# A change to a kernel

A Trainium2 kernel in raw Bass. Each change is traced through the code before it is run; then its result is given, and at the end why.

## The inputs

From the reference program:

~~~python
D_MODEL = 1024
BATCH = 1
SEQ = 256
DEPTH = 2
HEAD_DIM = 64
BLOCK = 128
A_Q_HEADS = 8
A_KV_HEADS = 2
A_WINDOW = 128
B_Q_HEADS = 8
B_KV_HEADS = 2
CMP_LEN = 32
CMP_STRIDE = 16
CMP_HIDDEN = 128
SLC_LEN = 64
N_SLC = 16
N_LOCAL_SLC = 2
B_WINDOW = 512
D_FF = 2816
CONV_WIDTH = 3
ROPE_THETA = 10000.0
EPS = 1e-6
TINY = 1e-30
A_WIDTH = A_Q_HEADS * HEAD_DIM
A_KV_WIDTH = A_KV_HEADS * HEAD_DIM
B_WIDTH = B_Q_HEADS * HEAD_DIM
B_KV_WIDTH = B_KV_HEADS * HEAD_DIM
N_NSA_GATES = 3 * B_Q_HEADS
IN_SIZES = (A_WIDTH, A_KV_WIDTH, A_KV_WIDTH,
            B_WIDTH, B_KV_WIDTH, B_KV_WIDTH, B_KV_WIDTH, B_KV_WIDTH, B_KV_WIDTH, B_KV_WIDTH,
            N_NSA_GATES, D_MODEL, D_MODEL)
IN_COLS = sum(IN_SIZES)
MIX_WIDTH = D_MODEL
ATTN_HEADS = 8
ATTN_HEAD_DIM = 64
ATTN_DIM = ATTN_HEADS * ATTN_HEAD_DIM
CONV_DIM = D_MODEL // 4
POOL_WINDOWS = (2, 4, 8, 16)
N_POOL_GROUPS = len(POOL_WINDOWS)
POOL_DIM = D_MODEL // 4
POOL_GD = POOL_DIM // N_POOL_GROUPS
Q_BLOCK = 128
def setup_inputs(seed=0):
    out = dict(first_inputs(seed))
    for name, value in second_inputs(seed + 1).items():
        if name != "x":
            out[name + "_2"] = value
    return out
def setup_inputs(seed=0):
    import zlib
    import numpy as np
    out = dict(_drawn_inputs(seed))
    spreads = {}
    factors = {'cmp_b1': 4.194, 'ffn_conv_b': 3.927, 'pool_scale_2': 4.378}
    for name, (base, spread) in spreads.items():
        noise = np.random.default_rng([zlib.crc32(name.encode()), seed]).standard_normal(out[name].shape)
        drawn = base * np.exp(spread * noise) if base else spread * noise
        out[name] = __import__('jax').numpy.asarray(drawn.astype(out[name].dtype))
    for name, factor in factors.items():
        out[name] = (out[name] * factor).astype(out[name].dtype)
    return out
~~~

## The kernel

This version passes the check below. Parts that the changes do not touch are left out, as marked.

~~~python
from contextlib import ExitStack
import numpy as np
import concourse.bass as bass
from concourse import mybir
F32 = mybir.dt.float32
F32R = mybir.dt.float32r
I32 = mybir.dt.int32
ALU = mybir.AluOpType
ACT = mybir.ActivationFunctionType
AX_X = mybir.AxisListType.X
ds = bass.ds
P = 128
S = 256
D = 1024
KD = D // P
DEPTH = 2
FF = 2816
KF = FF // P
HD = 64
EPS = 1e-6
TINY = 1e-30
NEG = -1e30
SCALE = HD ** -0.5
GATE_COL = 2048
GA_COL = GATE_COL + 24
N_CMP = 15
RING, RAW = 4, 3
CH = 2048
HALF = 512
TWO_PI = 2.0 * np.pi
PI_A = 6.28125
PI_B = float(np.float32(np.round((TWO_PI - PI_A) * 2.0 ** 20) / 2.0 ** 20))
PI_C = float(np.float32(TWO_PI - PI_A - PI_B))
ROUND = 12582912.0
PI_MAX = 3.1415925
Z_MAX = 20.0
CONST = {"ident": 128, "swap": 128, "ntri": 128, "stick": 128, "mask_a": 256, "mask_c": 256, "pair": 24,
# ... lines 38 to 42 left out
CONST_COLS = _n
def host_constants():
    c = np.zeros((P, CONST_COLS), np.float32)
    def put(name, a):
        at, w = CONST_AT[name]
        c[:, at:at + w] = np.asarray(a, np.float32).reshape(P, w)
# ... lines 49 to 67 left out
EARLY = 4
BRANCH = [("mix", 0), ("gate", 4), ("mix", 1), ("gate", 5), ("mix", 2), ("gate", 6), ("gate", 7), ("mix", 3)]
SKEW = 4
RINGP = 5
class Plan:
    def __init__(self):
        self.chunks, self.tiles, self.passes = 0, 0, 0
        self.size, self.free = [], []
        self.one = [self.first_block() for _ in range(DEPTH)]
        self.two = [self.second_block() for _ in range(DEPTH)]
    def wide(self, tiles, size=CH):
        c, t = self.chunks, self.tiles
        self.chunks, self.tiles = c + 1, t + tiles
        self.size.append(size)
        self.free.append(("sum", self.tiles))
        return c, t
    def token_major(self, groups, skew):
        n, c0, base = len(groups), self.chunks, self.passes
        def done(i, th):
            return base + i + 1 + (skew if th and i >= n - skew else 0)
        for i, (_, ks) in enumerate(groups):
            self.size.append(len(ks) * HALF)
            self.free.append(("pass", done(i, 1)))
        self.chunks += n
        self.passes += n + skew
        return dict(c=c0, groups=groups, skew=skew, late=n - skew < n // 2, half=(done(n // 2 - 1, 0), done(n // 2 - 1, 1)),
                    last=(done(n - 1, 0), done(n - 1, 1)))
    def up(self):
        return [self.wide(2) for _ in range(KF)]
    def down(self):
        cuts = [0, 2, 6, 10, 14, 18, 22]
        return self.token_major([(dh, list(range(x, y))) for dh in range(2) for x, y in zip(cuts, cuts[1:])], 3)
    def out(self, order):
        return self.token_major([(dh, list(range(x, x + 4))) for dh in range(2) for x in order], 3)
    def first_block(self):
        p = {"in": [self.wide(2) for _ in range(8)]}
        p["early"], p["cmp"] = [], []
        for j in range(EARLY):
            p["early"].append(self.wide(2))
            if j < 2:
                p["cmp"].append(self.wide(1))
        p["branch"] = [(kind, x, *self.wide(4 if kind == "mix" else 2)) for kind, x in BRANCH]
        p["mix_tile"] = [t for kind, _, _, t in p["branch"] if kind == "mix"]
        p["fill"] = p["mix_tile"][0]
        p["out"], p["up"], p["down"] = self.out((0, 4)), self.up(), self.down()
        return p
    def second_block(self):
        p = {"up": [self.up()], "down": [self.down()]}
        p["in"] = [self.wide(2) for _ in range(10)]
        p["out"] = self.out((4, 0))
        p["up"].append(self.up())
        p["down"].append(self.down())
        return p
PLAN = Plan()
PANELS = [0, 1, 2, 3, 4, 5, 9, 8, 7, 6]
QA, KA, KS, KW, VW, QB, KCB, VCB, VA, VS = 0, 4, 5, 6, 7, 8, 12, 13, 14, 15
PLACE = [QA, QA + 1, QA + 2, QA + 3, KA, VA, QB, QB + 1, QB + 2, QB + 3, KCB, VCB, KS, VS, KW, VW]
ROPE = [0, 1, 2, 3, 4, 6, 7, 8, 9, 12, 14]
VALS = [5, 13, 15]
KEYS = [(4, KA), (12, KS), (14, KW)]
UNITS = [(g, qb, hs) for g in range(2) for qb, hs in
         ((0, [4 * g + r for r in range(4)]), (1, [4 * g, 4 * g + 1]), (1, [4 * g + 2, 4 * g + 3]))]
MAPS = [(u, 0) for u in range(6)] + [(u, b) for u in range(6) for b in (1, 2)]
LAST_MAP = list(range(6)) + [7 + 2 * u for u in range(6)]
def build(nc, a, out):
    ctx = ExitStack()
    top = [(nc.sbuf_base + 31) // 32 * 32]
    def sb(name, shape, dt=F32, at=None):
        size = (int(np.prod(shape[1:])) * 4 + 31) // 32 * 32
        if at is None:
            at = top[0]
            top[0] += size
        return nc.alloc_sbuf_tensor_at(name, list(shape), dt, offset=at), at, at + size
# ... lines 141 to 146 left out
    X = sb("X", [P, 2, D])[0]
    G1 = sb("G1", [P, D])[0]
    G2 = sb("G2", [P, D])[0]
    low, low_at, _ = sb("low", [P, 4, S])
    ns = sb("ns", [P, 2, 8])[0]
# ... lines 152 to 171 left out
    KC = sb("KC", [P, 30])[0]
    VC = sb("VC", [16, 2, HD], at=cq_at)[0]
    H = sb("H", [P, 2, D], at=hsB_at)[0]
    GS = sb("GS", [48, 2 * S], at=hsB_at)[0]
    RH = sb("RH", [P, 2, 16, 60], F32R, at=hsB_at + 8192)[0]
    wg = sb("wg", [P, DEPTH, KD, 24], at=hsB_at + 8192)[0]
    HC = sb("HC", [P, 2, 30], at=hsB_at + 8192 + 7680)[0]
# ... lines 179 to 185 left out
    def ws(name, shape, dt=F32):
        h, _, w[0] = sb(name, shape, dt, at=w[0])
        assert w[0] <= ws_end, (name, w[0], ws_end)
        return h
    U1 = ws("U1", [P, 16, S])
    QR = ws("QR", [P, 4, S])
    KSW = ws("KSW", [P, 3, S])
    rows_at = w[0]
    PB = ws("PB", [P, RINGP, 512])
    PC = sb("PC", [P, 2, 8, 16], at=w[0])[0]
    PT = ws("PT", [P, 2, 512])
    SGE = ws("SGE", [P, 6, S])
    w[0] = ws_at
    SG = ws("SG", [P, 4, S])
    TA = ws("TA", [P, 4, S])
    MX = ws("MX", [P, 2, S])
    MS = ws("MS", [P, KD, 2 * S], F32R)
# ... lines 203 to 205 left out
    SP = ws("SP", [P, 4, 384])
    AB = ws("AB", [P, 4, 384])
    CU = ws("CU", [P, 2, S + 2])
    PS = ws("PS", [P, 5, S + 16])
# ... lines 210 to 216 left out
    PCT = U1[0:16, 8:16, :].rearrange("p (n j) t -> p n (j t)", n=4)
    bank = [ctx.enter_context(nc.psum_tensor(f"bank{n}", [P, 512], F32)) for n in range(8)]
    def C(name):
        at, n = CONST_AT[name]
        return const[:, at:at + n]
    ident = C("ident")
    B1, PSC, CV2 = 0, 4, 8
    def sem(name):
        return ctx.enter_context(nc.semaphore(name))
    landed = [sem(f"landed{n}") for n in range(RAW)]
    whi_ready, wlo_ready = sem("whi_ready"), sem("wlo_ready")
    rows_in, params_in, wg_in, consts_in, ident_in, masks_in = sem("rows_in"), sem("params_in"), sem("wg_in"), sem("consts_in"), sem("ident_in"), sem("masks_in")
    x_in, g1_in, g2_in = [sem("x_in0"), sem("x_in1")], sem("g1_in"), sem("g2_in")
    cleared, angles_ready, tables_ready, params_ready = sem("cleared"), sem("angles_ready"), sem("tables_ready"), sem("params_ready")
    rows_t, rows_out, out_done = sem("rows_t"), sem("rows_out"), sem("out_done")
    act_seq, dve_seq, pool_seq = sem("act_seq"), sem("dve_seq"), sem("pool_seq")
    sum_ready, low_ready, tile_out, pass_done = sem("sum_ready"), sem("low_ready"), sem("tile_out"), sem("pass_done")
    ss_ready, bias_ready, r_ready = sem("ss_ready"), sem("bias_ready"), sem("r_ready")
    yg_ready, x_ready, h_ready, ht_ready = sem("yg_ready"), sem("x_ready"), sem("h_ready"), sem("ht_ready")
    hi_ready, hs_ready = sem("hi_ready"), sem("hs_ready")
    wg_hi, wg_split, gates_part, gates_copied = sem("wg_hi"), sem("wg_split"), sem("gates_part"), sem("gates_copied")
    cur_ready, gain_ready = sem("cur_ready"), sem("gain_ready")
    gates_sum, gates_ready = sem("gates_sum"), sem("gates_ready")
    swap_ready, swap_used = sem("swap_ready"), sem("swap_used")
    cosmul_ready, rope_done, kswap_done = sem("cosmul_ready"), sem("rope_done"), sem("kswap_done")
    vt_ready, vt_out = sem("vt_ready"), sem("vt_out")
    cmp_in, cmp_hi, cmp_rhs, cmp_hid = sem("cmp_in"), sem("cmp_hi"), sem("cmp_rhs"), sem("cmp_hid")
    cmp_kv, cmp_kv_out = sem("cmp_kv"), sem("cmp_kv_out")
    cmp_z, cmp_x, cmp_e, cmp_p = sem("cmp_z"), sem("cmp_x"), sem("cmp_e"), sem("cmp_p")
    cmp_t, cmp_t_out = sem("cmp_t"), sem("cmp_t_out")
    scores_ready, nmax_ready, exp_ready, inv_ready = sem("scores_ready"), sem("nmax_ready"), sem("exp_ready"), sem("inv_ready")
    probs_ready, pt_ready, pt_out, pv_done = sem("probs_ready"), sem("pt_ready"), sem("pt_out"), sem("pv_done")
    o_hi, o_done = sem("o_hi"), sem("o_done")
    sg_ready, mix_ready, mix_hi, mix_split = sem("sg_ready"), sem("mix_ready"), sem("mix_hi"), sem("mix_split")
    c0_ready, conv_ready, act_ready, hid_ready = sem("c0_ready"), sem("conv_ready"), sem("act_ready"), sem("hid_ready")
    z_ready, min_ready, ln_ready, sp_ready = sem("z_ready"), sem("min_ready"), sem("ln_ready"), sem("sp_ready")
    stick_in = sem("stick_in")
# ... lines 254 to 258 left out
    def parts(c):
        return (0, PLAN.size[c] // 2), (PLAN.size[c] // 2, PLAN.size[c])
    def slot_free(eng, c):
        if c >= RING:
            kind, n = PLAN.free[c - RING]
            eng.wait_ge(sum_ready if kind == "sum" else pass_done, n)
    def y_bank(th, dh):
        return bank[4 + 2 * th + dh]
    def half(dh):
        return slice(dh * HALF, dh * HALF + HALF)
    STAGES = [p for l in PLAN.one for p in (l["out"], l["down"])] + \
             [p for l in PLAN.two for p in (l["down"][0], l["out"], l["down"][1])]
    LAST = len(STAGES)
    FACTOR = [1.0] + [1.0, 1.0] * DEPTH + [4.0, 1.0, 4.0] * DEPTH
    def ss_at(n, th, which):
        if n == 0:
            return 2 * th + which - 1
        base = 4 + 8 * (n - 1)
        if STAGES[n - 1]["late"]:
            return base + 4 * th + which + 1
        return base + (th + 1 if which == 0 else 2 + which + (1 if n == LAST else 3) * th)
    def bias_at(n, th, which):
        if n == 0:
            return th + 1
        base = 2 + 4 * (n - 1)
        if STAGES[n - 1]["late"]:
            return base + 2 * th + which + 1
        return base + (th + 1 if which == 0 else 3 + th)
    def r_at(n, th, which):
        return th + 1 if n == 0 else 2 + 4 * (n - 1) + (1 if n == LAST else 2) * th + which + 1
    def x_at(n, th, dh):
        return 4 * (n - 1) + 2 * th + dh + 1
    def h_at(n, th, dh):
        return 4 * n + 2 * th + dh + 1
    def gained_at(n, th):
        return 4 * (n - 1) + (2 + 2 * th if STAGES[n - 1]["late"] else 3 + th)
    THREE = [n != 0 for n in range(LAST)]
    EXTRA = [p["up"][2][1] for p in PLAN.one] + [p["in"][2][1] for p in PLAN.one[1:]] + [p[k][2][1] for p in PLAN.two for k in ("in",)] + \
            [p["up"][f][2][1] for p in PLAN.two for f in range(2)]
    EXTRA = {t + m: 4 + m for t in EXTRA for m in range(2)}
    PLACED = {p["early"][3][1] + m: 2 + m for p in PLAN.one for m in range(2)}
    PLACED.update({p["fill"] + m: 4 + m for p in PLAN.one for m in range(2)})
    def mix_order(x):
        return [(0, 0), (1, 0), (0, 1), (1, 1)] if x == 0 else [(0, 0), (0, 1), (1, 0), (1, 1)]
    def tile_bank(t):
        return bank[EXTRA[t] if t in EXTRA else PLACED.get(t, t % 4)]
    def gate_place(j):
        if j == 3:
            return tm[:, :, :]
        return SGE[:, 2 * j:2 * j + 2, :] if j < EARLY else SG[:, 2 * (j % 2):2 * (j % 2) + 2, :]
    def o_places(o):
        g, qb, hs = UNITS[o % 6]
        j0, nj = 4 * (o // 6) + hs[0] // 2, len(hs) // 2
        src = bank[2 + o % 2][:, 0:nj * P].rearrange("d (j q) -> d j q", q=P)
        return (lambda part: hsB[:, j0:j0 + nj, part * S + qb * P:part * S + qb * P + P]), src
    def score_place(i, x, keys):
        return bank[(4 if i % 2 else 0) + x % 2][:, x // 2 * keys:x // 2 * keys + keys]
    def z_bank(h):
        return bank[(4, 5, 0, 1, 2, 3, 5, 0)[h]]
    def pooled_place(n):
        return bank[7][:, n * S:n * S + S]
    class Seq:
        def __init__(self, eng, s):
            self.eng, self.s, self.n = eng, s, 0
        def link(self, ins):
            self.n += 1
            ins.then_inc(self.s, 1)
            self.eng.wait_ge(self.s, self.n)
    @block.sync
    def _(sp):
        post = [a[nm][l:l + 1, :] for l in range(DEPTH) for nm in ("attn_post_gain", "ffn_post_gain")]
        post += [a["norm_g_2"][l, g:g + 1, :] for l in range(DEPTH) for g in (1, 3, 5)]
        pre = [a[nm][l:l + 1, :] for l in range(DEPTH) for nm in ("attn_pre_gain", "ffn_pre_gain")]
        pre += [a["norm_g_2"][l, g:g + 1, :] for l in range(DEPTH) for g in (0, 2, 4)]
        def load(c, pieces):
            if c >= RAW:
                sp.wait_ge(wlo_ready, 2 * (c - RAW) + 2)
            for dst, src in pieces:
                sp.dma_start(dst, src).then_inc(landed[c % RAW], 16)
        def gain_pre(n):
            if n:
                sp.wait_ge(h_ready, 4 * n)
            sp.dma_start(G2[:, :], pre[n].broadcast_to([P, D])).then_inc(g2_in, 16)
        def gains(n):
            if n > 1:
                sp.wait_ge(yg_ready, 4 * (n - 1))
            sp.dma_start(G1[:, :], post[n - 1].broadcast_to([P, D])).then_inc(g1_in, 16)
            if n < LAST:
                gain_pre(n)
        def panel(c, w_, c0):
            v = w_[:, c0:c0 + 256].rearrange("(k p) n -> p k n", p=P)
            d = raw[:, c % RAW, :].rearrange("p (k n) -> p k n", n=256)
            load(c, [(d[:, x:x + 4], v[:, x:x + 4]) for x in (0, 4)])
        def two(c, views):
            d = raw[:, c % RAW, :].rearrange("p (m k n) -> p m k n", m=2, n=P)
            load(c, [(d[:, m], v_.rearrange("(k p) n -> p k n", p=P)) for m, v_ in enumerate(views)])
        def gate(L, j, c):
            two(c, [a["w_in"][L, :, GA_COL + b * D + j * P:GA_COL + b * D + j * P + P] for b in range(2)])
        def token_major(stage, w_):
            for i, (dh, ks) in enumerate(stage["groups"]):
                c, n = stage["c"] + i, len(ks)
                v = w_[ks[0] * P:(ks[0] + n) * P, half(dh)].rearrange("(k p) n -> p k n", p=P)
                d = raw[:, c % RAW, 0:n * HALF].rearrange("p (k n) -> p k n", n=HALF)
                load(c, [(d[:, x:y], v[:, x:y]) for x, y in ((0, n // 2), (n // 2, n))])
        at = CONST_AT["mask_cmp"][0]
        sp.dma_start(X[:, 0, :], a["x"][0, 0:P, :]).then_inc(x_in[0], 16)
        sp.dma_start(gain0[:, :], pre[0]).then_inc(g2_in, 16)
        sp.dma_start(const[:, 0:P], a["const"][:, 0:P]).then_inc(ident_in, 16)
        for L, p in enumerate(PLAN.one):
            n = 2 * L
            for s, (c, _) in enumerate(p["in"]):
                panel(c, a["w_in"][L], s * 256)
                if c == 0:
                    sp.dma_start(X[:, 1, :], a["x"][0, P:2 * P, :]).then_inc(x_in[1], 16)
                    sp.dma_start(posi[:, :], a["positions"][0:1, :].broadcast_to([P, S])).then_inc(consts_in, 16)
                    sp.dma_start(const[:, at:], a["const"][:, at:]).then_inc(consts_in, 16)
                if c == 1:
                    sp.dma_start(const[:, P:at], a["const"][:, P:at]).then_inc(masks_in, 16)
                if s == 6:
                    gains(n + 1)
# ... lines 379 to 400 left out
            def ffn(f, n_):
                for j, (c, _) in enumerate(p["up"][f]):
                    two(c, [a[nm][L, f, :, j * P:j * P + P] for nm in ("ffn_w_gate_2", "ffn_w_up_2")])
                    if j == 6:
                        gains(n_)
                token_major(p["down"][f], a["ffn_w_down_2"][L, f])
# ... lines 407 to 413 left out
        for th in range(2):
            sp.wait_ge(x_ready, x_at(LAST, th, 1))
            sp.dma_start(out[0, th * P:(th + 1) * P, :], X[:, th, :]).then_inc(out_done, 16)
        sp.wait_ge(out_done, 32)
    @block.scalar
    def _(act):
        seq = Seq(act, act_seq)
        cut, squares = [0], [0]
        def f(out_, in_, func, **kw):
            if func == ACT.Copy:
                return nc.scalar.activation(out_, in_, func, **kw)
            kw.setdefault("bias", 0.0)
            kw.setdefault("scale", 1.0)
            return nc.scalar.activation(out_, in_, func, **kw)
        def split_to(c, part=1):
            while cut[0] < min(2 * c + part + 1, 2 * PLAN.chunks):
                c_, part_ = cut[0] // 2, cut[0] % 2
                cut[0] += 1
                if part_ == 0:
                    act.wait_ge(landed[c_ % RAW], 32 * (c_ // RAW) + 32)
                    slot_free(act, c_)
                x, y = parts(c_)[part_]
                f(whi[c_ % RING][:, x:y], raw[:, c_ % RAW, x:y], ACT.Copy).then_inc(whi_ready, 1)
        def low_copy(t, n=S, scale=1.0):
            act.wait_ge(sum_ready, t + 1)
            if t in EXTRA:
                act.wait_ge(tile_out, t - 3)
            f(low[:, t % 4, 0:n], tile_bank(t)[:, n:2 * n], ACT.Copy, scale=scale).then_inc(low_ready, 1)
        def square(src, th, k):
            q = squares[0]
            squares[0] += 1
            if q >= 2:
                act.wait_ge(ss_ready, q - 1)
            junk = q % 2
            f(low[:, 2 * junk:2 * junk + 2, :].rearrange("p b t -> p (b t)"), src, ACT.Square,
              accum_out=ns[:, th, k:k + 1]).then_inc(ss_ready, 1)
        def first_square(n, th):
            act.wait_ge(pass_done, STAGES[n - 1]["half"][th])
            square(y_bank(th, 0)[:, :], th, 0)
        def rsqrt(n, th, which, factor):
            act.wait_ge(bias_ready, bias_at(n, th, which))
            act.wait_ge(ss_ready, ss_at(n, th, 1 + 2 * which))
            k = 4 * which
            seq.link(f(ns[:, th, k + 3:k + 4], ns[:, th, k + 1:k + 2], ACT.Ln, scale=factor / D, bias=ns[:, th, k + 2:k + 3]))
            f(ns[:, th, k + 3:k + 4], ns[:, th, k + 3:k + 4], ACT.Exp, scale=-0.5).then_inc(r_ready, 1)
        def norm(n, next_c):
            for th in range(2):
                act.wait_ge(pass_done, STAGES[n - 1]["last"][th])
                square(y_bank(th, 1)[:, :], th, 1)
                rsqrt(n, th, 0, FACTOR[n])
                if th:
                    split_to(next_c + 1)
                if n == LAST:
                    continue
                for dh in range(2):
                    act.wait_ge(x_ready, x_at(n, th, dh))
                    square(X[:, th, half(dh)], th, 4 + dh)
                rsqrt(n, th, 1, 1.0)
                if th == 0 and STAGES[n - 1]["late"]:
                    first_square(n, 1)
                split_to(next_c)
                high(n, th)
                if th == 0:
                    split_to(next_c + 1, 0)
        def high(n, th):
            for dh in range(2):
                act.wait_ge(ht_ready, h_at(n, th, dh))
                hT = y_bank(th, dh)[:, :].rearrange("p (k t) -> p k t", t=P)
                f(hsA[:, 4 * dh:4 * dh + 4, th * P:th * P + P], hT, ACT.Copy).then_inc(hi_ready, 1)
        def token_major(n, tiles):
            stage = STAGES[n - 1]
            steps = len(stage["groups"])
            for i in range(steps - stage["skew"] + 1):
                split_to(stage["c"] + i + 3)
                if i == min(steps // 2, steps - stage["skew"]):
                    act.preload_act_table_set("natural_log_exp_and_others")
                    act.wait_ge(tile_out, tiles)
                    first_square(n, 0)
                    if not stage["late"]:
                        first_square(n, 1)
            return stage["c"] + steps - stage["skew"] + 4
        act.preload_act_table_set("natural_log_exp_and_others")
        for th in range(2):
            act.wait_ge(x_in[th], 16)
            for dh in range(2):
                square(X[:, th, half(dh)], th, 4 + dh)
            rsqrt(0, th, 1, 1.0)
            if th == 0:
# ... lines 502 to 509 left out
        f(sinT[:, :], ang[:, 3, :], ACT.Sin)
        f(cosT[:, :], ang[:, 3, :], ACT.Sin, scale=0.5).then_inc(tables_ready, 1)
        for L, p in enumerate(PLAN.one):
            n0, t0 = 2 * L, p["in"][0][1]
            in_cs = [c for c, _ in p["in"]] + [p[k][n][0] for n in range(2) for k in ("early", "cmp")]
            for c in range(12):
# ... lines 516 to 518 left out
                if c in (7, 8):
                    n = c - 7
                    act.wait_ge(cmp_in, 2 * L + n + 1)
                    f(RH[:, n, :, 0:30], PB[:, n, 0:480].rearrange("p (k c) -> p k c", c=30), ACT.Copy).then_inc(cmp_hi, 1)
                if c in (9, 11):
                    low_copy(p["cmp"][c // 2 - 4][1], n=30)
# ... lines 525 to 531 left out
                if c == 3 and L == 0:
                    act.wait_ge(wg_in, 16 * DEPTH)
                    f(wgs[:, :, :, 0:24], wg[:, :, :, :], ACT.Copy).then_inc(wg_hi, 1)
                if c == 4:
                    act.wait_ge(gates_part, L + 1)
                    f(GS[:, :], bank[4][0:48, :], ACT.Copy).then_inc(gates_copied, 1)
                if c == 6:
                    act.wait_ge(gates_sum, L + 1)
# ... lines 540 to 545 left out
                for n, (t, place) in enumerate(KEYS):
                    if t // 2 + 1 == c:
                        act.wait_ge(rope_done, 11 * L + ROPE.index(t) + 1)
                        f(KSW[HD:P, n, :], U1[0:HD, place, :], ACT.Copy)
                        f(KSW[0:HD, n, :], U1[HD:P, place, :], ACT.Copy).then_inc(kswap_done, 1)
                for n, t in enumerate(VALS):
                    if t // 2 + 1 == c:
                        act.wait_ge(vt_ready, 3 * L + n + 1)
                        f(V1[:, n, :, :], bank[5][:, 0:S].rearrange("p (b k) -> p b k", k=P), ACT.Copy).then_inc(vt_out, 1)
                if c in (9, 11):
                    n = c // 2 - 4
# ... lines 557 to 563 left out
            f(KC[:, :], bank[6][:, 0:30], ACT.Copy)
            f(VC[0:N_CMP, :, :], bank[6][0:N_CMP, P:2 * P].rearrange("p (g d) -> p g d", g=2), ACT.Copy).then_inc(cmp_kv_out, 1)
            split_to(p["early"][3][0] + 2)
            low_copy(third + 1)
            act.wait_ge(cmp_x, L + 1)
            f(PC[:, :, :, 0:N_CMP], PC[:, :, :, 0:N_CMP], ACT.Exp, scale=SCALE).then_inc(cmp_e, 1)
            done = len(MAPS) * L
            for i in range(len(MAPS) + SKEW + 3):
                if i in (1, 2):
                    low_copy(fourth + i - 1)
                if i in (2, 3):
                    for n in (2 * i - 4, 2 * i - 3):
                        act.wait_ge(cmp_t, 4 * L + n + 1)
                        f(PCT[0:N_CMP, n, :], bank[6 + n % 2][0:N_CMP, :], ACT.Copy).then_inc(cmp_t_out, 1)
                m = i - SKEW - 2
                if m == len(MAPS) - 1:
                    low_copy(p["fill"])
                if m in LAST_MAP:
                    o = LAST_MAP.index(m)
                    act.wait_ge(pv_done, done + m + 1)
                    dst, src = o_places(o)
                    f(dst(0), src, ACT.Copy).then_inc(o_hi, 1)
                m = i - SKEW
                if m == len(MAPS) + 1:
                    low_copy(p["fill"] + 1)
                    split_to(p["early"][3][0] + 3)
                if 0 <= m < len(MAPS):
                    act.wait_ge(pt_ready, done + m + 1)
                    if m >= 2:
                        act.wait_ge(pv_done, done + m - 1)
                    f(PT[:, m % 2, :], bank[6 + m % 2][:, :], ACT.Copy).then_inc(pt_out, 1)
                if i < len(MAPS):
                    u, br = MAPS[i]
# ... lines 597 to 608 left out
            def sigmoids(j):
                g_ = gate_place(j)
                for n in range(2):
                    f(g_[:, n, :], g_[:, n, :], ACT.Sigmoid).then_inc(sg_ready, 1)
# ... lines 613 to 618 left out
            def mixed_hi(x):
                for m in range(2):
                    j = 2 * x + m
                    act.wait_ge(mix_ready, 8 * L + j + 1)
                    f(MS[:, j, 0:S], MX[:, m, :], ACT.Copy).then_inc(mix_hi, 1)
            for n_, (kind, x, c, t) in enumerate(p["branch"]):
                if kind == "gate" and n_ != 1:
# ... lines 626 to 641 left out
            for j, (c, t) in enumerate(p["up"]):
# ... lines 643 to 650 left out
                for n in range(2):
# ... lines 652 to 655 left out
                    f(CB[:, s, n, :], UB[:, s, n, 2:S + 2], ACT.Identity,
                      scale=convT[:, 2, k:k + 1], bias=convT[:, 3, k:k + 1]).then_inc(c0_ready, 1)
            act.wait_ge(conv_ready, 44 * L + 2 * KF)
            f(CB[:, 1, 0, :], CB[:, 1, 0, :], ACT.Gelu_apprx_tanh).then_inc(act_ready, 1)
            nxt = token_major(n0 + 2, p["up"][-1][1] + 2)
            norm(n0 + 2, nxt)
        for L, p in enumerate(PLAN.two):
# ... lines 663 to 683 left out
            def logs(h):
                s_ = SP[:, h % 4, :]
                act.wait_ge(min_ready, 8 * L + h + 1)
                seq.link(f(s_, s_, ACT.Exp))
                f(s_, s_, ACT.Ln, bias=col[:, 1:2]).then_inc(ln_ready, 1)
            def sticks(h):
                act.wait_ge(cum_ready, 8 * L + h + 1)
                f(AB[:, h % 4, :], z_bank(h)[:, 0:384], ACT.Exp).then_inc(ab_ready, 1)
            def heads_hi(s):
                act.wait_ge(stick_pv, 4 * L + s + 1)
                f(hsA[:, s, 0:S], bank[6 + s % 2][:, 0:S], ACT.Copy).then_inc(stick_hi, 1)
            for n, (c, t) in enumerate(p["in"]):
                if n < 9:
# ... lines 697 to 723 left out
    def _(dve):
# ... lines 725 to 727 left out
        def split_to(c, part=1):
            while cut[0] < min(2 * c + part + 1, 2 * PLAN.chunks):
                c_, part_ = cut[0] // 2, cut[0] % 2
                cut[0] += 1
                dve.wait_ge(whi_ready, cut[0])
                x, y = parts(c_)[part_]
                v.tensor_tensor(wlo[c_ % RING][:, x:y], raw[:, c_ % RAW, x:y], whi[c_ % RING][:, x:y].bitcast(F32), ALU.subtract)\
                    .then_inc(wlo_ready, 1)
        def tile_sum(t, dst, n=S, scale=1.0):
            b = t % 4
            dve.wait_ge(low_ready, t + 1)
            if scale == 1.0:
                v.tensor_tensor(dst, tile_bank(t)[:, 0:n], low[:, b, 0:n], ALU.add).then_inc(tile_out, 1)
            else:
                v.scalar_tensor_tensor(dst, tile_bank(t)[:, 0:n], scale, low[:, b, 0:n], ALU.mult, ALU.add).then_inc(tile_out, 1)
        def bias(n, th, which, factor):
            dve.wait_ge(ss_ready, ss_at(n, th, 2 * which))
            k = 4 * which
            v.tensor_scalar(ns[:, th, k + 2:k + 3], ns[:, th, k:k + 1], factor / D, factor * EPS, ALU.mult, ALU.add).then_inc(bias_ready, 1)
        def gained(n, th, dh):
            v.tensor_tensor(H[:, th, half(dh)], y_bank(th, dh)[:, :], G1[:, half(dh)], ALU.mult).then_inc(yg_ready, 1)
        def first_gains(n, ths):
            dve.wait_ge(g1_in, 16 * n)
            for th in ths:
                dve.wait_ge(ss_ready, ss_at(n, th, 0))
                gained(n, th, 0)
            for th in ths:
                bias(n, th, 0, FACTOR[n])
        def norm(n, next_c):
            for th in range(2):
                dve.wait_ge(ss_ready, ss_at(n, th, 1))
                gained(n, th, 1)
                dve.wait_ge(r_ready, r_at(n, th, 0))
                dve.wait_ge(yg_ready, gained_at(n, th))
                for dh in range(2):
                    v.scalar_tensor_tensor(X[:, th, half(dh)], H[:, th, half(dh)], ns[:, th, 3:4], X[:, th, half(dh)],
                                           ALU.mult, ALU.add).then_inc(x_ready, 1)
                if n == LAST:
                    continue
                dve.wait_ge(x_ready, x_at(n, th, 1))
                bias(n, th, 1, 1.0)
                scaled(n, th)
                if th == 0 and STAGES[n - 1]["late"]:
                    first_gains(n, (1,))
                if th == 0:
                    split_to(next_c, 0)
                lower(n, th)
                if th == 0:
                    split_to(next_c)
            if n < LAST:
                split_to(next_c + 1)
        def scaled(n, th):
            dve.wait_ge(r_ready, r_at(n, th, 1))
            if n:
                dve.wait_ge(g2_in, 16 * n + 16)
            else:
                dve.wait_ge(gain_ready, 1)
            for dh in range(2):
                v.scalar_tensor_tensor(H[:, th, half(dh)], X[:, th, half(dh)], ns[:, th, 7:8],
                                       G2[:, half(dh)] if n else bank[6 + dh][:, :], ALU.mult, ALU.mult).then_inc(h_ready, 1)
        def lower(n, th):
            for dh in range(2):
                dve.wait_ge(hi_ready, h_at(n, th, dh))
                hi = hsA[:, 4 * dh:4 * dh + 4, th * P:th * P + P]
                v.tensor_tensor(hsA[:, 4 * dh:4 * dh + 4, S + th * P:S + th * P + P],
                                y_bank(th, dh)[:, :].rearrange("p (k t) -> p k t", t=P), hi.bitcast(F32), ALU.subtract)\
                    .then_inc(hs_ready, 1)
        def token_major(n):
            stage = STAGES[n - 1]
            steps = len(stage["groups"])
            for i in range(steps - stage["skew"] + 1):
                split_to(stage["c"] + i + 3)
                if i == min(steps // 2, steps - stage["skew"]):
                    first_gains(n, (0,) if stage["late"] else (0, 1))
            return stage["c"] + steps - stage["skew"] + 4
        v.memset(ones[:, :], 1.0).then_inc(cleared, 1)
        v.memset(rows[:, :, :], 0.0).then_inc(cleared, 1)
        v.memset(poolw[:, :, :, :], 0.0).then_inc(cleared, 1)
        v.memset(nones[:, :], -1.0)
        v.memset(col[:, 1:2], 1.0)
        def turns():
            dve.wait_ge(consts_in, 32)
            seq.link(v.tensor_copy(ang[:, 0, :], posi[:, :]))
            seq.link(v.tensor_scalar(ang[:, 0, :], ang[:, 0, :], C("freq"), None, ALU.mult))
            k = ang[:, 1, :]
            seq.link(v.tensor_scalar(k, ang[:, 0, :], 1.0 / TWO_PI, ROUND, ALU.mult, ALU.add))
            seq.link(v.tensor_scalar(k, k, ROUND, None, ALU.subtract))
        def reduced(n):
            k, r = ang[:, 1, :], ang[:, n, :]
            seq.link(v.scalar_tensor_tensor(r, k, -PI_A, ang[:, 0, :], ALU.mult, ALU.add))
            seq.link(v.scalar_tensor_tensor(r, k, -PI_B, r, ALU.mult, ALU.add))
            seq.link(v.scalar_tensor_tensor(r, k, -PI_C, r, ALU.mult, ALU.add))
            v.tensor_scalar(r, r, PI_MAX, -PI_MAX, ALU.min, ALU.max).then_inc(angles_ready, 1)
# ... lines 821 to 837 left out
        def parameters():
            dve.wait_ge(rows_t, 1)
            v.tensor_copy(vecT[:, :], bank[5][:, 0:20])
            for k in range(3):
                v.tensor_copy(convT[:, k, :], bank[5][:, (1 + k) * P:(1 + k) * P + 88])
            v.tensor_copy(convT[:, 3, :], bank[4][:, S:S + 88])
            seq.link(v.tensor_copy(posT[:, :], bank[4][:, S + P:S + 2 * P]))
            dve.wait_ge(params_in, 16 * N_PARAMS)
            v.tensor_scalar(nsink[:, :, :], sink[:, :, :], -1.0, None, ALU.mult).then_inc(params_ready, 1)
            dve.wait_ge(params_ready, 1)
        for L, p in enumerate(PLAN.one):
            n0, t0 = 2 * L, p["in"][0][1]
            in_cs = [c for c, _ in p["in"]] + [p[k][n][0] for n in range(2) for k in ("early", "cmp")]
            def rope(r):
                t = ROPE[r]
                dst = U1[:, PLACE[t], :] if t < 6 or t > 9 else QR[:, t - 6, :]
                dve.wait_ge(swap_ready, 11 * L + r + 1)
                v.tensor_tensor(tm[:, r % 2, :], bank[6 + r % 2][:, 0:S], sinT[:, :], ALU.mult).then_inc(swap_used, 1)
                dve.wait_ge(swap_used, 11 * L + r + 1)
                dve.wait_ge(cosmul_ready, 11 * L + r + 1)
                v.tensor_tensor(dst, cq[:, r % 2, :], tm[:, r % 2, :], ALU.add).then_inc(rope_done, 1)
# ... lines 859 to 871 left out
            def cmp_lo(n):
                dve.wait_ge(cmp_hi, 2 * L + n + 1)
                v.tensor_tensor(RH[:, n, :, 30:60], PB[:, n, 0:480].rearrange("p (k c) -> p k c", c=30),
                                RH[:, n, :, 0:30].bitcast(F32), ALU.subtract).then_inc(cmp_rhs, 1)
# ... lines 876 to 918 left out
            def per_row(k):
                return stc[:, k, :].unsqueeze(2).broadcast_to([P, 16, N_CMP])
# ... lines 921 to 924 left out
            def cmp_normalize():
                dve.wait_ge(cmp_e, L + 1)
                seq.link(v.tensor_reduce(stc[:, 1, :], rowsP, AX_X, ALU.add))
                seq.link(v.tensor_scalar(stc[:, 1, :], stc[:, 1, :], TINY, None, ALU.max))
                seq.link(v.reciprocal(stc[:, 2, :], stc[:, 1, :]))
                seq.link(v.tensor_tensor(stc[:, 3, :], stc[:, 2, :], gate[:, :, 0], ALU.mult))
                v.tensor_tensor(rowsP, rowsP, per_row(3), ALU.mult).then_inc(cmp_p, 1)
# ... lines 932 to 975 left out
            def mixed_lo(x):
                for m in range(2):
                    j = 2 * x + m
                    dve.wait_ge(mix_hi, 8 * L + j + 1)
                    v.tensor_tensor(MS[:, j, S:2 * S], MX[:, m, :], MS[:, j, 0:S].bitcast(F32), ALU.subtract).then_inc(mix_split, 1)
# ... lines 981 to 1004 left out
            norm(n0 + 1, nxt)
            dve.wait_ge(ht_ready, h_at(n0 + 1, 1, 1))
            seq.link(v.memset(UB[:, :, :, 0:2], 0.0))
            def conv(j):
# ... lines 1009 to 1036 left out
            def ffn(k, n_):
                hid0 = KF * (DEPTH + 2 * L + k)
                for j, (c, t) in enumerate(p["up"][k]):
                    if j >= 2:
                        dve.wait_ge(hid_ready, hid0 + j - 1)
                    for n in range(2):
                        tile_sum(t + n, UB[:, j % 2, n, 2:S + 2])
                    split_to(c + 3)
                nxt = token_major(n_)
                norm(n_, nxt)
            ffn(0, n0 + 1)
            def clamped(h):
                dve.wait_ge(z_ready, 8 * L + h + 1)
                if h >= 4:
                    dve.wait_ge(cum_ready, 8 * L + h - 3)
                v.tensor_scalar(SP[:, h % 4, :], z_bank(h)[:, 0:384], Z_MAX, None, ALU.min).then_inc(min_ready, 1)
            def softplus(h):
                dve.wait_ge(ln_ready, 8 * L + h + 1)
                v.tensor_tensor(SP[:, h % 4, :], z_bank(h)[:, 0:384], SP[:, h % 4, :], ALU.max).then_inc(sp_ready, 1)
            def heads_lo(s):
                dve.wait_ge(stick_hi, 4 * L + s + 1)
                v.tensor_tensor(hsA[:, s, S:2 * S], bank[6 + s % 2][:, 0:S], hsA[:, s, 0:S].bitcast(F32), ALU.subtract)\
                    .then_inc(stick_done, 1)
            def pooled(n):
                dve.wait_ge(pool_sum, 2 * L + n + 1)
                k = PSC + 2 * L + n
                seq.link(v.tensor_scalar(hsA[:, 6 + n, 0:S], pooled_place(n), vecT[:, k:k + 1], 1.0, ALU.mult, ALU.mult))
                v.scalar_tensor_tensor(hsA[:, 6 + n, S:2 * S], pooled_place(n), vecT[:, k:k + 1],
                                       hsA[:, 6 + n, 0:S].bitcast(F32), ALU.mult, ALU.subtract).then_inc(side_done, 1)
# ... lines 1066 to 1099 left out
        def product(hid0, j, other, t=None):
            if hid0 + j:
                pool.wait_ge(hid_ready, hid0 + j)
            pool.wait_ge(act_ready, hid0 + j + 1)
            if t is not None:
                pool.wait_ge(tile_out, t + 2)
            x, y = CB[:, j % 2, 0, :], other
            dst = hid[:, j, :]
            g_.tensor_tensor(HB[:, j % 2, :], x, y, ALU.mult)
            seq.link(g_.tensor_tensor(dst[:, 0:S], x, y, ALU.mult))
            g_.tensor_tensor(dst[:, S:2 * S], HB[:, j % 2, :], dst[:, 0:S].bitcast(F32), ALU.subtract).then_inc(hid_ready, 1)
        def pin(dst, src, s_):
            pool.dma_start(dst, src).then_inc(s_, 16)
# ... lines 1113 to 1167 left out
            def ffn(k):
                for j, (_, t) in enumerate(p["up"][k]):
                    product(KF * (DEPTH + 2 * L + k), j, UB[:, j % 2, 1, 2:S + 2], t)
                pool.wait_ge(hid_ready, KF * (DEPTH + 2 * L + k + 1))
# ... lines 1172 to 1194 left out
                def tap(k):
                    at = CV2 + 6 * L + 2 * k + n
                    return vecT[:, at:at + 1]
# ... lines 1198 to 1212 left out
    def _(pe):
        mm = nc.tensor.matmul
        g32 = dict(skip_group_check=True)
        def chunk_here(c):
            pe.wait_ge(wlo_ready, 2 * c + 2)
        def tile(t, c, ks, beside=None, n=S):
            out_, slot = tile_bank(t), c % RING
            assert t not in EXTRA
            if t >= 4:
                pe.wait_ge(tile_out, t - 3)
            for x, (at, rhs) in enumerate(ks):
                def high():
                    return mm(out_[:, 0:2 * n], whi[slot][:, at:at + P], rhs[:, 0:2 * n], start=x == 0, stop=False, **g32)
                def lower():
                    return mm(out_[:, n:2 * n], wlo[slot][:, at:at + P], rhs[:, 0:n], start=False, stop=False, **g32)
                if x % 2:
                    lower()
                    ins = high()
                else:
                    high()
                    ins = lower()
                if x == len(ks) - 1:
                    ins.then_inc(sum_ready, 1)
                if beside is not None:
                    beside(x)
        def in_panel(m, k):
            return k * 256 + m * P
        def in_pair(m, k):
            return (m * KD + k) * P
        def two_tiles(ct, at):
            c, t = ct
            chunk_here(c)
            for m in range(2):
                tile(t + m, c, [(at(m, k), hsA[:, k, :]) for k in range(KD)])
        def transposes(n, th, halves=(0, 1)):
            for dh in halves:
                pe.wait_ge(h_ready, h_at(n, th, dh))
                for x in range(4):
                    k = 4 * dh + x
                    ins = nc.tensor.transpose(y_bank(th, dh)[:, x * P:x * P + P], H[:, th, k * P:k * P + P], ident)
                ins.then_inc(ht_ready, 1)
        def enter(n, chunks, at):
            def both(k, th):
                return hsA[:, k, :].rearrange("p (x t) -> p x t", x=2)[:, :, th * P:th * P + P]
            for c, t in chunks:
                pe.wait_ge(whi_ready, 2 * c + 2)
                for dh in range(2):
                    pe.wait_ge(hs_ready, h_at(n, 0, dh))
                    for m in range(2):
                        if dh == 0 and t + m >= 4 and t + m not in EXTRA:
                            pe.wait_ge(tile_out, t + m - 3)
                        out_ = tile_bank(t + m)[:, :].rearrange("p (x t) -> p x t", x=2)[:, :, 0:P]
                        if n and (c, t) == chunks[-1] and dh == m == 1:
                            transposes(n, 1, (0,))
                        for k in range(4 * dh, 4 * dh + 4):
# ... lines 1268 to 1272 left out
            for j, (c, t) in enumerate(chunks):
                chunk_here(c)
                def upper(m, k):
                    out_ = tile_bank(t + m)[:, :].rearrange("p (x t) -> p x t", x=2)[:, :, P:2 * P]
                    return mm(out_, whi[c % RING][:, at(m, k):at(m, k) + P], both(k, 1), start=False, stop=j == 0 and k == KD - 1, **g32)
                def lower(m, k):
                    return mm(tile_bank(t + m)[:, S:2 * S], wlo[c % RING][:, at(m, k):at(m, k) + P], hsA[:, k, 0:S],
                              start=False, stop=j > 0 and k == KD - 1, **g32)
                for dh in range(2):
                    if j == 0:
                        pe.wait_ge(hi_ready, h_at(n, 1, dh))
                        for m in range(2):
                            for k in range(4 * dh, 4 * dh + 4):
                                lower(m, k)
                    pe.wait_ge(hs_ready, h_at(n, 1, dh))
                    for m in range(2):
                        for k in range(4 * dh, 4 * dh + 4):
# ... lines 1290 to 1294 left out
        def token_major(n, src, waits=None, insert=None, lead=None):
            stage = STAGES[n - 1]
            groups, skew, c0 = stage["groups"], stage["skew"], stage["c"]
            steps, k_first, k_end = len(groups), groups[0][1][0], groups[-1][1][-1]
# ... lines 1299 to 1312 left out
            for i in range(steps - skew):
                chunk_here(c0 + i)
                for th in range(2):
                    if lead is not None and i == th == 0:
                        lead(lambda ks: products(0, 0, ks))
                    else:
                        ins = products(i, th)
                ins.then_inc(pass_done, 1)
            for i in range(steps - skew, steps):
                chunk_here(c0 + i)
                products(i, 0).then_inc(pass_done, 1)
            for i in range(steps - skew, steps):
                if i < steps - 1 or n == LAST:
                    products(i, 1).then_inc(pass_done, 1)
                else:
                    ks = groups[i][1]
                    ins = products(i, 1, ks[:insert])
                    if insert < len(ks):
                        transposes(n, 0)
                        ins = products(i, 1, ks[insert:])
                    ins.then_inc(pass_done, 1)
        pe.wait_ge(cleared, 1)
        pe.wait_ge(g2_in, 16)
        for dh in range(2):
            ins = mm(bank[6 + dh][:, :], ones[:, :], gain0[:, half(dh)], start=True, stop=True, **g32)
# ... lines 1338 to 1345 left out
                def product(m):
                    def of(x):
                        k = 8 * m + x
                        if k == 0:
                            chunk_here(c)
                            pe.wait_ge(tile_out, t - 3)
                            pe.wait_ge(cmp_rhs, 2 * L + n + 1)
                        mm(out_[:, 0:60], whi[slot][:, k * P:k * P + P], RH[:, n, k, :], start=k == 0, stop=False, **g32)
                        ins = mm(out_[:, 30:60], wlo[slot][:, k * P:k * P + P], RH[:, n, k, 0:30], start=False, stop=k == 15, **g32)
                        if k == 15:
                            ins.then_inc(sum_ready, 1)
                    return of
                return product
            def early_tile(j, m, beside=None):
                c, t = p["early"][j]
                chunk_here(c)
                tile(t + m, c, [(in_pair(m, k), hsA[:, k, :]) for k in range(KD)], beside)
# ... lines 1363 to 1437 left out
            def mixed_tile(c, t, m, b):
                chunk_here(c)
                tile(t, c, [((4 * b + k) * 256 + m * P, hsB[:, 4 * b + k, :]) for k in range(4)])
# ... lines 1441 to 1492 left out
                    def every_other(ap, e):
                        return ap.rearrange("k (j e q) -> k j e q", e=2, q=P)[:, :, e, :]
# ... lines 1495 to 1526 left out
            def ffn(k, n_):
                enter(n_ - 1, p["up"][k][:3], in_pair)
                for ct in p["up"][k][3:]:
                    two_tiles(ct, in_pair)
                token_major(n_, hid, lambda k_: (hid_ready, KF * (DEPTH + 2 * L + k) + k_ + 1), 2)
# ... lines 1532 to 1549 left out
            def sums(h):
                b_, s_ = z_bank(h), SP[:, h % 4, :]
                pe.wait_ge(sp_ready, done + h + 1)
                mm(b_[:, 0:S + P], C("ntri"), s_, start=False, stop=False, **g32)
                mm(b_[:, P:S], nones[:, :], s_[:, S:S + P], start=False, stop=True, **g32).then_inc(cum_ready, 1)
# ... lines 1555 to 1606 left out
            def last_heads(out_products):
                out_products([4, 5])
                sums(7)
                values(2)
                out_products([6, 7])
                values(3)
                pe.wait_ge(stick_done, 4 * L + 3)
            def ready(k):
                return (stick_done, 4 * L + k + 1) if k < 4 else (sc_ready, 2 * L + k - 3) if k < 6 else (side_done, 2 * L + k - 5)
# ... lines 1616 to 1618 left out
N_ROWS = 3 + 4 + 2
N_PARAMS = 1 + 2 * 5
INPUTS = ["x", "positions", "attn_pre_gain", "attn_post_gain", "ffn_pre_gain", "ffn_post_gain", "w_in", "attn_sinks",
# ... lines 1622 to 1624 left out
def kernel(**inputs):
    from concourse import bacc
    from concourse.bass_utils import run_bass_kernel_spmd
    nc = bacc.Bacc("TRN2", target_bir_lowering=False, num_devices=1)
    arrays = {n: np.ascontiguousarray(inputs[n]) for n in INPUTS}
    arrays["const"] = host_constants()
    handles = {n: nc.dram_tensor(f"in_{n}", v.shape, mybir.dt.from_np(v.dtype), kind="ExternalInput").ap()
               for n, v in arrays.items()}
    out = nc.dram_tensor("result", (1, S, D), F32, kind="ExternalOutput").ap()
    build(nc, handles, out)
    got = run_bass_kernel_spmd(nc, [{f"in_{n}": v for n, v in arrays.items()}], core_ids=[0])
    return got.results[0]["result"]
~~~

## The check

Each version is built for the chip and then run in the instruction-level simulator with its race detector on. The run must end, and the outputs must be finite and agree with the reference within bounds. A version can fail by a data race, a semaphore race, a deadlock, NaN or inf, wrong values, a read of memory that it has not written, or a refusal by the build. The simulator fills memory that was never written with NaN and refuses most reads of bytes that still belong to an earlier tile. The race detector takes semaphore waits and drains, with what follows from them, as order. Queue order serves between TensorE's matmuls and transposes, except in the row-tile case below; on another engine it does not order a compute instruction's write after an earlier compute instruction's read, whatever the distance. It also counts as data races, when nothing orders them, two engines on one PSUM bank and 32-partition quadrant, reads included; two matmuls from different row tiles of one tiling mode into one bank and quadrant; and two Pool instructions in which different Q7 cores both read or both write the same 16 partitions, the cores being counted from each operand's start partition. A wait on an engine's compute instruction covers its earlier compute instructions. Most reads of SBUF or PSUM bytes last written under another tensor's name are refused, padding included.

## Change 1, to the kernel above

~~~diff
--- before.py
+++ after.py
@@ -232,7 +232,8 @@
     act_seq, dve_seq, pool_seq = sem("act_seq"), sem("dve_seq"), sem("pool_seq")
     sum_ready, low_ready, tile_out, pass_done = sem("sum_ready"), sem("low_ready"), sem("tile_out"), sem("pass_done")
     ss_ready, bias_ready, r_ready = sem("ss_ready"), sem("bias_ready"), sem("r_ready")
-    yg_ready, x_ready, h_ready, ht_ready = sem("yg_ready"), sem("x_ready"), sem("h_ready"), sem("ht_ready")
+    yg_ready, x_ready, ht_ready = sem("yg_ready"), sem("x_ready"), sem("ht_ready")
+    xg_ready, h_ready = sem("xg_ready"), [sem("h_ready0"), sem("h_ready1")]
     hi_ready, hs_ready = sem("hi_ready"), sem("hs_ready")
     wg_hi, wg_split, gates_part, gates_copied = sem("wg_hi"), sem("wg_split"), sem("gates_part"), sem("gates_copied")
     cur_ready, gain_ready = sem("cur_ready"), sem("gain_ready")
@@ -337,7 +338,8 @@
                 sp.dma_start(dst, src).then_inc(landed[c % RAW], 16)
         def gain_pre(n):
             if n:
-                sp.wait_ge(h_ready, 4 * n)
+                sp.wait_ge(h_ready[0], 2 * n)
+                sp.wait_ge(h_ready[1], 2 * n)
             sp.dma_start(G2[:, :], pre[n].broadcast_to([P, D])).then_inc(g2_in, 16)
         def gains(n):
             if n > 1:
@@ -469,6 +471,9 @@
                     act.wait_ge(x_ready, x_at(n, th, dh))
                     square(X[:, th, half(dh)], th, 4 + dh)
                 rsqrt(n, th, 1, 1.0)
+                act.wait_ge(r_ready, r_at(n, th, 1))
+                act.wait_ge(xg_ready, 2 * (n - 1) + th + 1)
+                f(H[:, th, half(0)], H[:, th, half(0)], ACT.Copy, scale=ns[:, th, 7:8]).then_inc(h_ready[0], 1)
                 if th == 0 and STAGES[n - 1]["late"]:
                     first_square(n, 1)
                 split_to(next_c)
@@ -755,7 +760,7 @@
                 bias(n, th, 0, FACTOR[n])
         def norm(n, next_c):
             for th in range(2):
-                dve.wait_ge(ss_ready, ss_at(n, th, 1))
+                dve.wait_ge(pass_done, STAGES[n - 1]["last"][th])
                 gained(n, th, 1)
                 dve.wait_ge(r_ready, r_at(n, th, 0))
                 dve.wait_ge(yg_ready, gained_at(n, th))
@@ -764,16 +769,17 @@
                                            ALU.mult, ALU.add).then_inc(x_ready, 1)
                 if n == LAST:
                     continue
+                dve.wait_ge(g2_in, 16 * n + 16)
+                dve.wait_ge(x_ready, x_at(n, th, 0))
+                v.tensor_tensor(H[:, th, half(0)], X[:, th, half(0)], G2[:, half(0)], ALU.mult).then_inc(xg_ready, 1)
                 dve.wait_ge(x_ready, x_at(n, th, 1))
                 bias(n, th, 1, 1.0)
                 scaled(n, th)
                 if th == 0 and STAGES[n - 1]["late"]:
                     first_gains(n, (1,))
                 if th == 0:
-                    split_to(next_c, 0)
+                    split_to(next_c, 0 if STAGES[n - 1]["late"] else 1)
                 lower(n, th)
-                if th == 0:
-                    split_to(next_c)
             if n < LAST:
                 split_to(next_c + 1)
         def scaled(n, th):
@@ -782,9 +788,9 @@
                 dve.wait_ge(g2_in, 16 * n + 16)
             else:
                 dve.wait_ge(gain_ready, 1)
-            for dh in range(2):
+            for dh in range(2) if n == 0 else (1,):
                 v.scalar_tensor_tensor(H[:, th, half(dh)], X[:, th, half(dh)], ns[:, th, 7:8],
-                                       G2[:, half(dh)] if n else bank[6 + dh][:, :], ALU.mult, ALU.mult).then_inc(h_ready, 1)
+                                       G2[:, half(dh)] if n else bank[6 + dh][:, :], ALU.mult, ALU.mult).then_inc(h_ready[dh], 1)
         def lower(n, th):
             for dh in range(2):
                 dve.wait_ge(hi_ready, h_at(n, th, dh))
@@ -1246,7 +1252,7 @@
                 tile(t + m, c, [(at(m, k), hsA[:, k, :]) for k in range(KD)])
         def transposes(n, th, halves=(0, 1)):
             for dh in halves:
-                pe.wait_ge(h_ready, h_at(n, th, dh))
+                pe.wait_ge(h_ready[dh], 2 * n + th + 1)
                 for x in range(4):
                     k = 4 * dh + x
                     ins = nc.tensor.transpose(y_bank(th, dh)[:, x * P:x * P + P], H[:, th, k * P:k * P + P], ident)
~~~

### Trace

1. The diff, hunk by hunk.
- Semaphores: `h_ready` becomes the list `h_ready0`, `h_ready1`; `xg_ready` is new.
- SP `gain_pre`: waits for `h_ready[0] >= 2n` and `h_ready[1] >= 2n` in place of `h_ready >= 4n`, before the DMA into `G2`.
- ACT `norm`: after `rsqrt(n, th, 1, 1.0)`, waits on `r_ready` and `xg_ready`, then an in-place Copy of `H[:, th, half(0)]` with scale `ns[:, th, 7:8]`, incrementing `h_ready[0]`.
- DVE `norm`, top of the `th` loop: the wait on `ss_ready` at `ss_at(n, th, 1)` becomes a wait on `pass_done` at `["last"][th]`, ahead of `gained(n, th, 1)`, which reads `y_bank(th, 1)`.
- DVE `norm`, middle: a new product of `X` and `G2` into `H[:, th, half(0)]`, incrementing `xg_ready`; `split_to(next_c, ...)` before `lower` takes part 0 or 1, and the call after `lower` goes.
- DVE `scaled`: for n > 0 only dh = 1; the increment goes to `h_ready[dh]`.
- PE `transposes`: waits for `h_ready[dh] >= 2n + th + 1`.

2. Do the new counts match? Two semaphores are added and one removed, a growth of one. Stage 0: `scaled(0, th)` increments each of `h_ready[0]` and `h_ready[1]` once per th, giving 1 and 2, and `transposes(0, th)` waits for `th + 1`. For n ≥ 1, ACT alone increments `h_ready[0]` and DVE alone `h_ready[1]`, once per (n, th): n = 1 gives 3 and 4, n = 5 gives 11 and 12, n = 9 gives 19 and 20, equal to `2n + th + 1`. LAST = 2·2 + 3·2 = 10, and at n = 10 both engines `continue` before the new lines. `xg_ready` reaches 1, 2 at n = 1 and 17, 18 at n = 9, which is `2 * (n - 1) + th + 1`. The counts agree.

3. Can different increments meet a wait on `h_ready[0]`? Values 1 and 2 come from DVE, value 3 from ACT. The ACT increment to 3 follows `act.wait_ge(xg_ready, 1)`, a later DVE instruction than `scaled(0, 1)`, so it is ordered after both DVE increments.

4. Can the DMA into `G2` overtake a reader? `gain_pre(n)` overwrites what stage n − 1 read. The readers are the new product and `scaled(n - 1, th)`. `h_ready[1] >= 2n` is reached by `scaled(n - 1, 1)`, the last of those DVE instructions, and a wait on it covers the earlier ones. The new product itself sits behind `dve.wait_ge(g2_in, 16 * n + 16)`, the same value `scaled` uses.

5. Is the new product into `H[:, th, half(0)]` ordered? It reads `X[:, th, half(0)]` and overwrites the `H` half that the residual `scalar_tensor_tensor` at dh = 0 read. `dve.wait_ge(x_ready, x_at(n, th, 0))` waits on exactly that instruction: value 1 for n = 1, th = 0, value 3 for th = 1. Both the read of `X` and the overwrite of `H` are covered. ACT's `square(X[:, th, half(0)], ...)` may run alongside, but both are SBUF reads. All operands are fp32 SBUF tensors starting at partition 0.

6. Is the ACT Copy ordered and right? `act.wait_ge(r_ready, r_at(n, th, 1))` waits on ACT's own Exp that writes `ns[:, th, 7:8]` (k = 4, k + 3 = 7): value 4 for n = 1, th = 0 and 6 for th = 1. `xg_ready` covers the DVE write of `H`. The Trainium skill, "ScalarE: Activation LUTs", has the scale as an immediate or a per-partition pointer. The result is (X·G2)·r in place of (X·r)·G2, a rounding difference only. `scaled` writes `half(1)`, disjoint bytes. The next DVE write of `H[:, th, half(0)]` under that name is `gained(n + 1, th, 0)`, after `lower` has waited on `hi_ready`, an ACT instruction later than the Copy.

7. Does the moved `split_to` close a cycle? `late` is `n - skew < n // 2`: for `down`, 12 − 3 = 9 is not below 6; for `out`, 4 − 3 = 1 is below 2. For a `down` stage DVE now needs `whi_ready` for both parts of `next_c` before `lower(n, 0)`. ACT issues `split_to(next_c)` (part 1 by default) before `high(n, 0)`, and the waits in front of it are `r_ready`, `xg_ready`, and `slot_free`. `xg_ready` and `bias_ready` are incremented on DVE before the `split_to`, so no wait points back. For a late stage part 1 of `next_c` is deferred to the final `split_to(next_c + 1)`. PE needs it at `chunk_here(c)` in the second loop of `enter`, after `transposes(n, 1, (0,))`; the lines that place the remaining transpose are left out, as is part of `token_major`. The printed lines show no cycle.

8. What goes with the removed `ss_ready` wait? ACT runs `act.wait_ge(pass_done, STAGES[n - 1]["last"][th])` and then `square(y_bank(th, 1)[:, :], th, 1)`, which reads the whole bank and increments `ss_ready`. For n = 1 (late, base 4): `first_square(1, 0)` gives 5, and the square of `y_bank(0, 1)` gives 6 = `ss_at(1, 0, 1)`. The old DVE wait for 6 put `gained(1, 0, 1)` after that square.

9. What orders the two reads now? DVE waits for the same `pass_done` value as ACT. For n = 1, groups = 4, skew = 3, base = 0: `done(3, 0)` = 4 and `done(3, 1)` = 7. At `pass_done` = 4, ACT reads `y_bank(0, 1)` = `bank[5]`, and DVE's `gained(1, 0, 1)` reads `y_bank(0, 1)[:, :]`, also `bank[5]`, on all 128 partitions. The earlier DVE waits on `ss_ready` are in `first_gains` and `bias(1, 0, 0)`, both `ss_at(1, 0, 0)` = 5, the square of `bank[4]`. The wait on `r_ready`, which would cover the square, comes after `gained`. In the other direction, ACT has no wait on `yg_ready` before `square`. Neither read precedes the other.

10. Is a read against a read a fault? The Trainium skill, "PSUM — Partial Sum Buffer", states that two engines on one bank and quadrant collide, a ScalarE read with a VectorE read included, and that the readers mostly get wrong data. The check counts it as a data race too. The pair recurs at th = 1 on `bank[7]` at `pass_done` = 7; there DVE has seen `ss_ready` up to `ss_at(1, 1, 0)` = 9 through `first_gains(1, (1,))`, and the square of `bank[7]` is number 10. It recurs at every stage through n = 10.

11. Weighing. Steps 2 to 6 close on printed waits, and step 7 shows no cycle. Steps 8 to 10 show an unordered ACT and DVE pair on one PSUM bank, with no semaphore edge on any schedule. It is first met at n = 1, th = 0 on `bank[5]`, just after the first `out` projection and ahead of the first new instruction in `norm`. The forecast is a data race reported there.

Verdict before the run: it fails with a data race (chance of passing: 3 in 100).

### Result

The version failed with a data race.

~~~text
PsumBankConflict: PSUM bank conflict (core 0): Activation READ(bank5) and the earlier DVE READ(bank5) both use PSUM bank 5, partitions 0-31, and nothing orders them: the earlier instruction is DVE instruction #349 and engine Activation is only synchronized with DVE instructions through #344.
Prior Instruction I-5362 : DVE TensorTensor wait:S[pass_done]>=4 out=[dt.float32@H_88_set+512:[[2048, 128], [1, 512]]] in=[dt.float32@bank5_set:[[512, 128], [1, 512]], dt.float32@G1_62_set+512:[[1024, 128], [1, 512]]] op=AluOpType.mult  update:S[yg_ready]++1
Current Instruction I-1504 : ACT Activation wait:S[ss_ready]>=4 out=[dt.float32@low_64_set+512:[[1024, 128], [1, 512]], dt.float32@ns_65_set+1:[[16, 128], [1, 1]]] in=[dt.float32@bank5_set:[[512, 128], [1, 512]], 0, 1, 0] func=ActivationFunctionType.Square  update:S[ss_ready]++1
~~~

## Trying a fix

Step 9 found it: DVE I-5362 is `gained(1, 0, 1)` behind `pass_done` >= 4, and ACT I-1504 is the `bank5` square, whose `ss_ready` >= 4 concerns older squares. The repair must put the pair in order; the old `ss_ready` wait does.

~~~diff
--- before.py
+++ after.py
@@ -761,5 +761,5 @@
         def norm(n, next_c):
             for th in range(2):
-                dve.wait_ge(pass_done, STAGES[n - 1]["last"][th])
+                dve.wait_ge(ss_ready, ss_at(n, th, 1))
                 gained(n, th, 1)
                 dve.wait_ge(r_ready, r_at(n, th, 0))
~~~

DVE again reads `y_bank(th, 1)` only after the ACT square that follows `pass_done`, at every stage and th, n = 10 included. No count changes, and the square needs nothing from `gained`, so no cycle arises. The Copy of `H`, the split `h_ready` and the moved `split_to` stay, and have waits on the printed lines. A second fault could hide in the left-out lines, or in a left-out use of `h_ready`. Chance of passing: 88 in 100.

The patched version passed the check.

The run confirms that the restored `ss_ready` wait orders the pair on `bank[5]`; the patched version was not run on a chip. It cures the fault and gives up one part of the change, the release of `gained(n, th, 1)` at `pass_done`. The shared line serves each n and th, so no other place needs mending. The feared left-out use of `h_ready` was no open risk: the failing version had already been built.

## Why change 1 failed

The rule comes from the Trainium skill, "PSUM — Partial Sum Buffer": two engines on one bank and quadrant collide, reads against reads included. Before the change `dve.wait_ge(ss_ready, ss_at(n, th, 1))`, value 6 for the first pair, kept `gained` behind the square, which itself waits for the matmuls. By the same page a chip would be harmed where the reads overlap, with `PSUM_COLLISION`, status 1004 and mostly wrong data read (not run).

The trace in hindsight. Step 9 decided it, with the rule in step 10, and both hold. Step 2 is false in its tally: three semaphores are added (`h_ready0`, `h_ready1`, `xg_ready`) and one is removed, a growth of two, not one; its counts of increments and waits are right, and the slip does not touch the verdict. Step 7 gives too short a list of the waits around ACT's `split_to(next_c)`: `norm` also waits on `pass_done`, `bias_ready`, `ss_ready` and `x_ready` before it, and `split_to` itself waits on `landed`. Its finding of no cycle is not changed by that. Step 7 also rested partly on left-out lines of `enter` and `token_major`; the patched version keeps the moved `split_to`, the split `h_ready`, `xg_ready` and the ACT Copy, so its pass bears out the rest of steps 2 to 7 for the check: no deadlock, no race, values within bounds. The recurrence in step 10, on `bank[7]` at `pass_done` = 7 and at later stages, recounts correctly but was not shown by a run, since the message reports one pair. The trace named no second fault, and the patched version showed none.

To carry over. When a change moves a PSUM reader's wait from another reading engine's semaphore to the producer's semaphore, check whether the old wait also kept the two readers of that bank and quadrant apart, since ScalarE and VectorE reads collide there.
